# Transformer block with state-space mixer, pooling branch and gated convolutional feed-forward

A Trainium2 kernel in Tile, and a series of changes to it. Each change is traced through the code, then its result is given.

The kernel runs most of its large matrix products as seven-product Strassen-type block products: `Forms` builds the operand combinations, `split` stores each as a high and a low float32r part, and `wino_pair` accumulates three TensorE products per combination in PSUM banks of tag "g". The state-space part loops over 8 chunks and 4 groups, with `front` of the next pair issued before `back` of the current one. ScalarE evaluates the table functions, VectorE and GpSimd do most of the elementwise work, and SyncE issues the DMAs between DRAM tiles and SBUF. Tile derives every semaphore from the accesses in the code, and each tag's `bufs` count limits how many of its tiles are live. Pools opened on stacks are closed between phases so that later phases can use their space.

## The inputs

The reference program's inputs, by name, type and shape:

~~~text
x: float32 [1, 1024, 1024]
c: float32 [1, 1024]
w_ada: float32 [1, 1024, 6144]
b_ada: float32 [1, 6144]
g_norm1: float32 [1, 1024]
w_in: float32 [1, 1024, 8224]
ssd_conv_w: float32 [1, 4, 3072]
ssd_conv_b: float32 [1, 3072]
ssd_dt_bias: float32 [1, 32]
ssd_a_log: float32 [1, 32]
ssd_d: float32 [1, 32]
g_ssd_norm: float32 [1, 2048]
w_ssd_out: float32 [1, 2048, 1024]
w_pool_grp: float32 [1, 4, 256, 256]
pool_scale: float32 [1, 1024]
w_pool_out: float32 [1, 1024, 1024]
w_out: float32 [1, 1024, 1024]
g_norm2: float32 [1, 1024]
w_ffn_in: float32 [1, 1024, 5632]
ffn_conv_w: float32 [1, 3, 2816]
ffn_conv_b: float32 [1, 2816]
w_ffn_out: float32 [1, 2816, 1024]
g_final: float32 [1024]
~~~

## The kernel

This version passes the check below.

~~~python
from contextlib import ExitStack
import numpy as np
import concourse.bass as bass
import concourse.tile as tile
from concourse import mybir
from concourse._compat import with_exitstack
F32 = mybir.dt.float32
F32R = mybir.dt.float32r
AF = mybir.ActivationFunctionType
ALU = mybir.AluOpType
AX = mybir.AxisListType
PSUM = bass.MemoryType.PSUM
P = 128
S = 1024
T = 512
NC = 8
G = 4
EPS = 1e-6
FH = 2816
NH = FH // P
Z0, X0, B0, C0, DT0, PI0, GT0 = 0, 2048, 4096, 4608, 5120, 5152, 6176
DT_AFTER = 13
POUT_AT = (3, 7, 11, 15, 19, 23, 27, 30)
def in_pairs():
    out = []
    for g in range(4):
        out.append((("B", g), ("C", g)))
    for i in range(8):
        out.append((("xs", 2 * i), ("xs", 2 * i + 1)))
    for i in range(8):
        out.append((("z", 2 * i), ("z", 2 * i + 1)))
        if i % 2 == 0:
            out.append((("p", i), ("p", i + 1)))
    for i in range(8):
        out.append((("g", 2 * i), ("g", 2 * i + 1)))
    return out
def in_column(t):
    kind, i = t
    return {"z": Z0, "xs": X0, "B": B0, "C": C0, "p": PI0, "g": GT0}[kind] + i * P
PCOL = {}
_at = 0
for _n, _w in (("b_ada", 48), ("g1", 8), ("cw", 96), ("cb", 24), ("d", 16), ("gs", 16), ("ps", 8),
               ("g2", 8), ("fw", 66), ("fb", 22), ("gf", 8), ("dtb", 1)):
    PCOL[_n] = _at
    _at += _w
NPRM = _at
MOD = {"shift1": 0, "scale1": 8, "gate1": 16, "shift2": 24, "scale2": 32, "gate2": 40}
@with_exitstack
def block_kernel(ctx, tc, xT, crow, wada, prm_d, alog, w_in, w_dt, w_grp, w_pout, w_sout, w_out, w_fin, w_fout,
                 cst, outT):
    nc = tc.nc
    V, A, PL, PE = nc.vector, nc.scalar, nc.gpsimd, nc.tensor
    def dram(name, shape):
        return tc.dram_tile(shape, F32, name=name)
    xbc_d = dram("xbc_d", [24, P, S])
    z_d = dram("z_d", [16, P, S])
    pool_d = dram("pool_d", [8, P, S])
    gate_d = dram("gate_d", [16, P, S])
    dt_d = dram("dt_d", [32, S])
    row_d = dram("row_d", [NC, 32, P])
    dtp_d = dram("dtp_d", [P, 4, 256])
    y_d = dram("y_d", [16, P, S])
    mix_d = dram("mix_d", [8, P, S])
    m_d = dram("m_d", [8, P, S])
    h1_d = dram("h1_d", [8, P, S])
    hid_d = dram("hid_d", [NH, P, S])
    ffn_d = dram("ffn_d", [8, P, S])
    const = ctx.enter_context(tc.tile_pool(name="const", bufs=1))
    ident = const.tile([P, P], F32, name="ident")
    tri = const.tile([P, P], F32, name="tri")
    ones = const.tile([P, P], F32, name="ones")
    rcnt = const.tile([P, 16], F32, name="rcnt")
    prm = const.tile([P, NPRM], F32, name="prm")
    mod = const.tile([P, 48], F32, name="mod")
    gs1 = const.tile([P, 8], F32, name="gs1")
    gs2 = const.tile([P, 8], F32, name="gs2")
    eps = const.tile([P, 1], F32, name="eps")
    cond_stack = ExitStack()
    cond = cond_stack.enter_context(tc.tile_pool(name="condp", bufs=1, side="right")).tile([P, 1024], F32, name="cond")
    V.memset(eps, EPS)
    def pcol(name, i=0):
        c = PCOL[name] + i
        return prm[:, c:c + 1]
    def mcol(name, i):
        c = MOD[name] + i
        return mod[:, c:c + 1]
    wp = ctx.enter_context(tc.tile_pool(name="wp", bufs=1))
    def split(dst, src, lo_eng=None):
        A.copy(dst[:, 0], src)
        (lo_eng or V).tensor_tensor(dst[:, 1], src, dst[:, 0].bitcast(F32), op=ALU.subtract)
    def load_w(wd, half):
        raws = []
        for b in range(2):
            r = wp.tile([P, 2, half * P], F32, name="wr", tag="wr", bufs=3, padded_shape=[P, 2, T])
            nc.sync.dma_start(r, wd[:, 2 * b:2 * b + 2])
            raws.append(r)
        return {"21": raws[0][:, 0], "11": raws[0][:, 1], "12": raws[1][:, 0], "22": raws[1][:, 1]}
    def wform(src, n):
        t = wp.tile([P, 2, n], F32R, name="wf", tag="wf", bufs=9, padded_shape=[P, 2, T])
        split(t, src)
        return t
    def wsum(a, b, op, n):
        t = wp.tile([P, n], F32, name="wsum", tag="ws", bufs=4, padded_shape=[P, T])
        PL.tensor_tensor(t, a, b, op=op)
        return t
    class Forms:
        def __init__(self, n, tmp, alloc1, alloc2):
            self.n, self.tmp, self.alloc = n, tmp, (alloc1, alloc2)
            self.f = {}
            self.order = tuple(range(n))
        def put(self, which, name, j, src, eng=None):
            t = self.alloc[which](name, j)
            split(t, src, eng)
            self.f[name, j] = t
        def first(self, j, x1, b22, eng=None):
            eng = eng or V
            b11, b12 = x1[:, :T], x1[:, T:]
            t1, t2 = self.tmp(), self.tmp()
            eng.tensor_tensor(t1, b12, b11, op=ALU.subtract)
            self.put(0, "11", j, b11)
            eng.tensor_tensor(t2, b22, t1, op=ALU.subtract)
            self.put(0, "T2", j, t2)
            self.put(0, "T1", j, t1)
        def second(self, j, x1, x2):
            b11, b12, b21, b22 = x1[:, :T], x1[:, T:], x2[:, :T], x2[:, T:]
            t3 = self.tmp()
            PL.tensor_tensor(t3, b22, b12, op=ALU.subtract)
            self.put(1, "T3", j, t3)
            self.put(1, "21", j, b21)
            self.put(1, "22", j, b22)
            PL.tensor_tensor(b11, b21, b11, op=ALU.subtract)
            PL.tensor_tensor(b11, b11, t3, op=ALU.subtract)
            self.put(1, "T4", j, b11)
    def form_alloc(pool):
        return lambda name, j: pool.tile([P, 2, T], F32R, name=f"x{name}_{j}", tag=f"x{name}_{j}")
    def wino_pair(ps, tmp, cfp, wd, forms, kouter=False, hook=None, cbufs=4):
        half = forms.n
        n = half * P
        raw = load_w(wd, half)
        s1 = wsum(raw["21"], raw["22"], ALU.add, n)
        s2 = wsum(s1, raw["11"], ALU.subtract, n)
        s3 = wsum(raw["11"], raw["21"], ALU.subtract, n)
        s4 = wsum(raw["12"], s2, ALU.subtract, n)
        bx, bz, bw = (ps.tile([P, T], F32, name=m, tag="g", bufs=6) for m in ("bx", "bz", "bw"))
        def go(bank, a, x, start):
            w = wform(a, n)
            for i, k in enumerate(forms.order):
                one(bank, w, x, k, start and i == 0, i == half - 1)
        def one(bank, w, x, k, start, stop):
            for i, (wi, xi) in enumerate(((0, 0), (0, 1), (1, 0))):
                PE.matmul(bank, w[:, wi, k * P:(k + 1) * P], forms.f[x, k][:, xi], start=start and i == 0,
                          stop=stop and i == 2, skip_group_check=True)
        c1 = cfp.tile([P, S], F32, name="cf", tag="cf", bufs=cbufs)
        c2 = cfp.tile([P, S], F32, name="cf", tag="cf", bufs=cbufs)
        hook = hook or (lambda fi, h, c: None)
        p1, u2, cc = tmp(), tmp(), tmp()
        if kouter:
            ws = [(bx, wform(raw["11"], n), "11"), (bz, wform(s2, n), "T2"), (bw, wform(s1, n), "T1")]
            for i, k in enumerate(forms.order):
                for bank, w, x in ws:
                    one(bank, w, x, k, i == 0, i == half - 1)
            A.copy(p1, bx)
        else:
            go(bx, raw["11"], "11", True)
            A.copy(p1, bx)
            go(bz, s2, "T2", True)
        V.tensor_tensor(u2, bz, p1, op=ALU.add)
        if not kouter:
            go(bw, s1, "T1", True)
        V.tensor_tensor(cc, bw, p1, op=ALU.add)
        go(bz, s3, "T3", False)
        V.tensor_tensor(c2[:, T:], bz, cc, op=ALU.add)
        hook(1, 1, c2)
        go(bx, raw["12"], "21", False)
        A.copy(c1[:, :T], bx)
        hook(0, 0, c1)
        go(bw, s4, "22", False)
        V.tensor_tensor(c1[:, T:], bw, u2, op=ALU.add)
        hook(0, 1, c1)
        go(bz, raw["22"], "T4", False)
        V.tensor_tensor(c2[:, :T], bz, p1, op=ALU.add)
        hook(1, 0, c2)
        return c1, c2
    def expln_set():
        ins = A.preload_act_table_set("natural_log_exp_and_others")
        tc.keep_in_program_order(ins)
        return ins
    def pool(name, **kw):
        return tc.tile_pool(name=name, bufs=1, reuse_waits="tile", **kw)
    def hsl(h):
        return slice(h * T, (h + 1) * T)
    psm = ctx.enter_context(pool("psm", space=PSUM))
    psa_stack = ExitStack()
    psa = psa_stack.enter_context(pool("psa", space=PSUM))
    xpool_stack = ExitStack()
    xpool = xpool_stack.enter_context(pool("xpool", side="right"))
    KO = (0, 4, 1, 5, 2, 6, 3, 7)
    nc.sync.dma_start(cond, crow.partition_broadcast(P))
    nc.sync.dma_start(ones, cst[:, 2 * P:3 * P])
    xt = [None] * 8
    for k in KO:
        t = xpool.tile([P, S], F32, name=f"x{k}")
        nc.sync.dma_start(t, xT[k])
        xt[k] = t
    A.activation(cond, cond, AF.Silu)
    nc.sync.dma_start(prm, prm_d)
    def ada(pool_, f, **kw):
        wt = pool_.tile([P, 1024], F32, name="wa", **kw)
        nc.sync.dma_start(wt, wada[f])
        V.tensor_tensor_reduce(out=wt, in0=wt, in1=cond, scale=1.0, scalar=0.0, op0=ALU.mult, op1=ALU.add,
                               accum_out=mod[:, f:f + 1])
    with pool("adap") as adap:
        rstd1 = adap.tile([P, S], F32, name="rstd1")
        ss = [psm.tile([P, T], F32, name="ss", tag="m", bufs=2) for _ in range(2)]
        for i, k in enumerate(KO):
            sq = adap.tile([P, S], F32, name="sq", tag="sq", bufs=2)
            A.activation(sq, xt[k], AF.Square)
            for h in range(2):
                PE.matmul(ss[h], ones, sq[:, hsl(h)], start=i == 0, stop=i == 7)
        with tc.issue_after(expln_set().ins):
            for h in range(2):
                A.activation(rstd1[:, hsl(h)], ss[h], AF.Ln, bias=eps, scale=1.0 / 1024)
            A.activation(rstd1, rstd1, AF.Exp, scale=-0.5)
        wdt = adap.tile([P, 8, 32], F32, name="wdt", tag="wdt")
        nc.sync.dma_start(wdt, w_dt)
        dps = [psm.tile([P, T], F32, name="ss", tag="m", bufs=2) for _ in range(2)]
        for i, k in enumerate(KO):
            for f in (8 + k, k):
                ada(adap, f, tag="wa", bufs=6)
            V.tensor_tensor(mod[:, k:k + 1], mod[:, k:k + 1], pcol("b_ada", k), op=ALU.add)
            V.tensor_scalar(mod[:, 8 + k:9 + k], mod[:, 8 + k:9 + k], pcol("b_ada", 8 + k), 1.0, op0=ALU.add,
                            op1=ALU.add)
            V.tensor_tensor(gs1[:, k:k + 1], mod[:, 8 + k:9 + k], pcol("g1", k), op=ALU.mult)
            (V if i < 3 else PL).tensor_tensor(xt[k], xt[k], rstd1, op=ALU.mult)
            A.activation(xt[k], xt[k], AF.Identity, bias=mcol("shift1", k), scale=gs1[:, k:k + 1])
            for h in range(2):
                PE.matmul(dps[h][:32], wdt[:, k], xt[k][:, hsl(h)], start=i == 0, stop=i == 7)
        dtr = adap.tile([32, S], F32, name="dtr", tag="dtr")
        for h in range(2):
            A.activation(dtr[:, hsl(h)], dps[h][:32], AF.Identity, bias=pcol("dtb")[:32])
        nc.sync.dma_start(dt_d, dtr)
    nc.sync.dma_start(ident, cst[:, 0:P])
    nc.sync.dma_start(tri, cst[:, P:2 * P])
    nc.sync.dma_start(rcnt, cst[:, 3 * P:3 * P + 16])
    xf_stack = ExitStack()
    xf1 = xf_stack.enter_context(pool("xf1"))
    xf2 = xf_stack.enter_context(pool("xf2"))
    def xtmp():
        return wp.tile([P, T], F32, name="xtmp", tag="ws", bufs=4)
    forms = Forms(4, xtmp, form_alloc(xf1), form_alloc(xf2))
    for j in range(4):
        forms.first(j, xt[j], xt[j + 4][:, T:])
    for j in range(4):
        forms.second(j, xt[j], xt[j + 4])
    xpool_stack.close()
    cfp_stack = ExitStack()
    cfp = cfp_stack.enter_context(pool("cfp", side="right"))
    evp = cfp_stack.enter_context(pool("evp", side="right"))
    def acct():
        return cfp.tile([P, S], F32, name="acc", tag="acc", bufs=2)
    def evt():
        return evp.tile([P, T], F32, name="ev", tag="ev", bufs=4)
    def conv(dst, src, wname, bname, i, taps):
        A.activation(dst, src, AF.Identity, bias=pcol(bname, i), scale=pcol(wname, i * taps + taps - 1))
        for k in range(1, taps):
            V.scalar_tensor_tensor(out=dst[:, k:], in0=src[:, :S - k], scalar=pcol(wname, i * taps + taps - 1 - k),
                                   in1=dst[:, k:], op0=ALU.mult, op1=ALU.add)
    def in_epilogue(t, c):
        kind, i = t
        if kind in ("B", "C", "xs"):
            ct = i if kind == "xs" else (16 if kind == "B" else 20) + i
            sl = i if kind == "xs" else 16 + 2 * i + (kind == "C")
            o = acct()
            conv(o, c, "cw", "cb", ct, 4)
            A.activation(o, o, AF.Silu)
            nc.sync.dma_start(xbc_d[sl], o)
        elif kind == "z":
            A.activation(c, c, AF.Silu)
            nc.sync.dma_start(z_d[i], c)
        elif kind == "g":
            A.activation(c, c, AF.Sigmoid)
            nc.sync.dma_start(gate_d[i], c)
        else:
            w = 2 << (i // 2)
            cur, d = c, 1
            while d < w:
                o = acct()
                (PL if i % 2 else V).tensor_tensor(o[:, d:], cur[:, d:], cur[:, :S - d], op=ALU.add)
                V.tensor_copy(o[:, :d], cur[:, :d])
                cur, d = o, d * 2
            e = evp.tile([P, 16], F32, name="edge", tag="edge", bufs=1)
            V.tensor_tensor(e[:, :w - 1], cur[:, :w - 1], rcnt[:, :w - 1], op=ALU.mult)
            V.tensor_tensor(e[:, :w - 1], e[:, :w - 1], c[:, :w - 1], op=ALU.subtract)
            V.scalar_tensor_tensor(out=cur[:, w - 1:], in0=cur[:, w - 1:], scalar=1.0 / w, in1=c[:, w - 1:],
                                   op0=ALU.mult, op1=ALU.subtract)
            V.tensor_copy(cur[:, :w - 1], e[:, :w - 1])
            nc.sync.dma_start(pool_d[i], cur)
    def dt_chain():
        dtn = cfp.tile([P, S], F32, name="dtn", tag="acc", bufs=2)
        nc.sync.dma_start(dtn[:32], dt_d)
        w = cfp.tile([P, 4, 256], F32, name="dtw", tag="cf", bufs=4)
        o = cfp.tile([P, 4, 256], F32, name="dto", tag="cf", bufs=4)
        x, te, t2, dt = (w[:, i] for i in range(4))
        a2, ld, dd, ee = (o[:, i] for i in range(4))
        tp = psm.tile([P, NC, 32], F32, name="tp", tag="m", bufs=2)
        for c in range(NC):
            PE.transpose(tp[:, c], dtn[:32, c * P:(c + 1) * P], ident[:32, :32])
        V.tensor_copy(x, tp.rearrange("p c h -> p (c h)"))
        V.scalar_tensor_tensor(out=te, in0=x, scalar=-1.0, in1=x, op0=ALU.mult, op1=ALU.min)
        A.activation(te, te, AF.Exp)
        V.tensor_scalar(t2, te, 2.0, None, op0=ALU.add)
        V.reciprocal(t2, t2)
        V.tensor_tensor(te, te, t2, op=ALU.mult)
        V.tensor_tensor(t2, te, te, op=ALU.mult)
        V.tensor_scalar(dt, t2, 1.0 / 17, 1.0 / 15, op0=ALU.mult, op1=ALU.add)
        for k in (13, 11, 9, 7, 5, 3):
            V.tensor_tensor(dt, dt, t2, op=ALU.mult)
            V.tensor_scalar(dt, dt, 1.0 / k, None, op0=ALU.add)
        V.tensor_tensor(dt, dt, t2, op=ALU.mult)
        V.scalar_tensor_tensor(out=dt, in0=dt, scalar=1.0, in1=te, op0=ALU.add, op1=ALU.mult)
        V.tensor_scalar(x, x, 0.0, None, op0=ALU.max)
        V.scalar_tensor_tensor(out=dt, in0=dt, scalar=2.0, in1=x, op0=ALU.mult, op1=ALU.add)
        an = t2[:, :32]
        nc.sync.dma_start(an, alog.partition_broadcast(P))
        A.activation(an, an, AF.Exp)
        da = te
        V.scalar_tensor_tensor(out=da.rearrange("p (c h) -> p c h", h=32), in0=dt.rearrange("p (c h) -> p c h", h=32),
                               scalar=-1.0, in1=an[:, None, :].broadcast_to([P, NC, 32]), op0=ALU.mult, op1=ALU.mult)
        acum = x
        pa = psm.tile([P, 256], F32, name="pa", tag="m", bufs=2)
        PE.matmul(pa, tri, da, start=True, stop=True)
        V.tensor_copy(acum, pa)
        pt = psm.tile([P, 256], F32, name="pt", tag="m", bufs=2)
        PE.matmul(pt, ones, da, start=True, stop=True)
        V.tensor_tensor(dd, pt, acum, op=ALU.subtract)
        V.tensor_scalar(dd, dd, 0.0, None, op0=ALU.min)
        A.activation(dd, dd, AF.Exp)
        A.activation(ee, pt, AF.Exp)
        V.tensor_tensor(dd, dd, dt, op=ALU.mult)
        V.tensor_scalar(dt, dt, 1e-38, None, op0=ALU.max)
        A.activation(ld, dt, AF.Ln)
        V.tensor_tensor(a2, acum, ld, op=ALU.subtract)
        nc.sync.dma_start(dtp_d, o)
        rowt = cfp.tile([P, NC, P], F32, name="rowt", tag="acc", bufs=2)
        for h in range(2):
            pr = psm.tile([32, 4, P], F32, name="pr", tag="m", bufs=2)
            for c in range(4):
                cc = 4 * h + c
                PE.transpose(pr[:, c], acum[:, cc * 32:(cc + 1) * 32], ident)
            V.tensor_copy(rowt[:32, 4 * h:4 * h + 4], pr)
        nc.sync.dma_start(row_d.rearrange("c h l -> h c l"), rowt[:32])
    ada_left = list(range(16, 48))
    for n, (ta, tb) in enumerate(in_pairs()):
        c1, c2 = wino_pair(psa, evt, cfp, w_in[n], forms, kouter=n == 0)
        in_epilogue(ta, c1)
        in_epilogue(tb, c2)
        if n == DT_AFTER:
            dt_chain()
        if n >= 1:
            ada(wp, ada_left.pop(0), tag="wr", bufs=3)
        if n == 30:
            ada(wp, ada_left.pop(0), tag="wr", bufs=3)
    V.tensor_tensor(mod[:, 16:], mod[:, 16:], prm[:, PCOL["b_ada"] + 16:PCOL["b_ada"] + 48], op=ALU.add)
    V.scalar_tensor_tensor(out=gs2, in0=mod[:, 32:40], scalar=1.0, in1=prm[:, PCOL["g2"]:PCOL["g2"] + 8],
                           op0=ALU.add, op1=ALU.mult)
    cfp_stack.close()
    cond_stack.close()
    xf_stack.close()
    psa_stack.close()
    pb_stack = ExitStack()
    xp = pb_stack.enter_context(pool("xp"))
    ssd_stack = ExitStack()
    sp = ssd_stack.enter_context(pool("sp", side="right"))
    pss = ssd_stack.enter_context(pool("pss", space=PSUM))
    lnexp = expln_set()
    def expln(*a, **k):
        with tc.issue_after(lnexp.ins):
            A.activation(*a, **k)
    dtp = sp.tile([P, 4, 256], F32, name="dtp")
    nc.sync.dma_start(dtp, dtp_d)
    state = [sp.tile([P, T], F32, name=f"state{g}") for g in range(G)]
    def front(c, g):
        cs = slice(c * P, (c + 1) * P)
        hs = slice(c * 32 + g * 8, c * 32 + g * 8 + 8)
        xs = sp.tile([P, 4, P], F32, name="xs", bufs=3)
        nc.sync.dma_start(xs, xbc_d[4 * g:4 * g + 4, :, cs].rearrange("j p l -> p j l"))
        bc = sp.tile([P, 2, P], F32, name="bc", bufs=3)
        nc.sync.dma_start(bc, xbc_d[16 + 2 * g:18 + 2 * g, :, cs].rearrange("j p l -> p j l"))
        row = sp.tile([P, 8, P], F32, name="row", bufs=2)
        nc.sync.dma_start(row, row_d[c, 8 * g:8 * g + 8].partition_broadcast(P))
        zs = sp.tile([P, 4, P], F32, name="zs", bufs=3)
        nc.sync.dma_start(zs, z_d[4 * g:4 * g + 4, :, cs].rearrange("j p l -> p j l"))
        bt, ct = bc[:, 0], bc[:, 1]
        cb = pss.tile([P, 3, P], F32, name="cb", tag="cb", bufs=2)
        PE.matmul(cb[:, 0], bt, ct, start=True, stop=True)
        xtp = pss.tile([P, 8, 64], F32, name="xtp", tag="tr")
        xv = xtp.rearrange("p h d -> p (h d)")
        for j in range(4):
            PE.transpose(xv[:, j * P:(j + 1) * P], xs[:, j], ident)
        xk = sp.tile([P, 8, 64], F32, name="xk", bufs=2)
        A.copy(xk, xtp)
        cbm = sp.tile([P, P], F32, name="cbm", bufs=2)
        V.tensor_tensor(cbm, cb[:, 0], tri, op=ALU.mult)
        e = sp.tile([P, 8, P], F32, name="e", bufs=2)
        for h in range(8):
            q = c * 32 + g * 8 + h
            V.tensor_scalar(e[:, h], row[:, h], dtp[:, 0, q:q + 1], dtp[:, 1, q:q + 1], op0=ALU.subtract, op1=ALU.min)
        expln(e, e, AF.Exp)
        V.tensor_tensor(e, e, cbm[:, None, :].broadcast_to([P, 8, P]), op=ALU.mult)
        yd = pss.tile([P, 4, P], F32, name="yd", tag="yd")
        for h in range(8):
            o = 64 * (h % 2)
            PE.matmul(yd[o:o + 64, h // 2], xk[:, h], e[:, h], start=True, stop=True, skip_group_check=True)
        er = yo = None
        if c:
            er = sp.tile([P, 4, P], F32, name="er", bufs=2)
            rv = row.rearrange("p (j i) l -> p i j l", i=2)
            for i in range(2):
                expln(er[64 * i:64 * i + 64], rv[64 * i:64 * i + 64, i], AF.Exp)
            yo = pss.tile([P, 4, P], F32, name="yo", tag="yo")
            for j in range(4):
                PE.matmul(yo[:, j], state[g][:, j * P:(j + 1) * P], ct, start=True, stop=True, skip_group_check=True)
        if c < NC - 1:
            PE.transpose(cb[:, 1], bt, ident)
            bk = sp.tile([P, P], F32, name="bk", bufs=2)
            A.copy(bk, cb[:, 1])
            xde = sp.tile([P, 8, 64], F32, name="xde", bufs=2)
            PL.tensor_tensor(xde, xk, dtp[:, 2, hs][:, :, None].broadcast_to([P, 8, 64]), op=ALU.mult)
            sn = pss.tile([P, T], F32, name="sn", tag="sn")
            PE.matmul(sn, bk, xde.rearrange("p h d -> p (h d)"), start=True, stop=True)
            if c:
                sv = state[g].rearrange("p (h d) -> p h d", d=64)
                PL.tensor_tensor(sv, sv, dtp[:, 3, hs][:, :, None].broadcast_to([P, 8, 64]), op=ALU.mult)
                V.tensor_tensor(state[g], sn, state[g], op=ALU.add)
            else:
                A.copy(state[g], sn)
        return cs, g, xs, zs, cb, yd, yo, er
    def back(cs, g, xs, zs, cb, yd, yo, er):
        yv = sp.tile([P, 4, P], F32, name="yv", bufs=3)
        for j in range(4):
            V.scalar_tensor_tensor(out=yv[:, j], in0=xs[:, j], scalar=pcol("d", 4 * g + j), in1=yd[:, j],
                                   op0=ALU.mult, op1=ALU.add)
        if yo is not None:
            V.tensor_tensor(er, yo, er, op=ALU.mult)
            PL.tensor_tensor(yv, yv, er, op=ALU.add)
        PL.tensor_tensor(yv, yv, zs, op=ALU.mult)
        sq = sp.tile([P, 4, P], F32, name="sq", bufs=1)
        A.activation(sq, yv, AF.Square)
        for j in range(4):
            PE.matmul(cb[:, 2], ones, sq[:, j], start=j == 0, stop=j == 3, skip_group_check=True)
        rs = sp.tile([P, P], F32, name="rs", bufs=2)
        expln(rs, cb[:, 2], AF.Ln, bias=eps, scale=1.0 / 512)
        expln(rs, rs, AF.Exp, scale=-0.5)
        V.tensor_tensor(yv, yv, rs[:, None, :].broadcast_to([P, 4, P]), op=ALU.mult)
        nc.sync.dma_start(y_d[4 * g:4 * g + 4, :, cs].rearrange("j p l -> p j l"), yv)
    def half_tile():
        return wp.tile([P, T], F32, name="ht", tag="ws", bufs=4)
    def pool_gemms():
        pb = []
        for g in range(4):
            px = {}
            for k in range(2):
                raw = wp.tile([P, S], F32, name="wr", tag="wr", bufs=3)
                nc.sync.dma_start(raw, pool_d[2 * g + k])
                for h in range(2):
                    px[k, h] = wform(raw[:, hsl(h)], T)
            wr = wp.tile([P, T], F32, name="wr", tag="wr", bufs=3, padded_shape=[P, 2 * T])
            nc.sync.dma_start(wr, w_grp[g])
            wv = wform(wr, T).rearrange("p s (k f) -> p s k f", k=2)
            for f in range(2):
                o = xp.tile([P, 2, 2, T], F32R, name=f"pb{2 * g + f}", tag=f"pb{2 * g + f}")
                for h in range(2):
                    q = psm.tile([P, T], F32, name="q", tag="m", bufs=2)
                    n = 0
                    for k in range(2):
                        for wi, xi in ((0, 0), (0, 1), (1, 0)):
                            PE.matmul(q, wv[:, wi, k, f * P:(f + 1) * P], px[k, h][:, xi], start=n == 0, stop=n == 5)
                            n += 1
                    pf = half_tile()
                    A.mul(pf, q, pcol("ps", 2 * g + f))
                    split(o[:, h], pf)
                pb.append(o)
                yield
        for j in range(4):
            raw = load_w(w_pout[j], 4)
            wq = {k: wform(raw[k], T) for k in ("11", "12", "21", "22")}
            for f, lo, hi in ((j, "11", "12"), (j + 4, "21", "22")):
                for h in range(2):
                    gb = half_tile()
                    nc.sync.dma_start(gb, gate_d[8 + f, :, hsl(h)])
                    q = psm.tile([P, T], F32, name="q", tag="m", bufs=2)
                    n = 0
                    for k in range(8):
                        wt = wq[lo if k < 4 else hi]
                        ks = slice((k % 4) * P, (k % 4 + 1) * P)
                        for wi, xi in ((0, 0), (0, 1), (1, 0)):
                            PE.matmul(q, wt[:, wi, ks], pb[k][:, h, xi], start=n == 0, stop=n == 23)
                            n += 1
                    V.tensor_tensor(gb, q, gb, op=ALU.mult)
                    nc.sync.dma_start(mix_d[f, :, hsl(h)], gb)
                    yield
    work = pool_gemms()
    for _ in range(4):
        next(work)
    todo = [(c, g) for c in range(NC) for g in range(G)]
    pend = front(*todo[0])
    for _ in range(4):
        next(work)
    for n in range(32):
        nxt = front(*todo[n + 1]) if n < 31 else None
        back(*pend)
        pend = nxt
        if n in POUT_AT:
            next(work, None)
    ssd_stack.close()
    ps2 = ctx.enter_context(pool("ps2", space=PSUM))
    ev2 = ctx.enter_context(pool("ev2", side="right"))
    cf2 = ctx.enter_context(pool("cf2", side="right"))
    xg1 = ctx.enter_context(pool("xg1", side="right"))
    for _ in work:
        pass
    pb_stack.close()
    xg2 = ctx.enter_context(pool("xg2"))
    total = ev2.tile([P, S], F32, name="total")
    def cf():
        return cf2.tile([P, S], F32, name="cf", tag="cf", bufs=5)
    def hacc():
        return cf2.tile([P, T], F32, name="hacc", tag="hacc", bufs=2)
    def etmp():
        return ev2.tile([P, T], F32, name="etmp", tag="ev", bufs=4)
    def load_forms(src, pairs, fix=None, have=None):
        fm = Forms(len(pairs), etmp, form_alloc(xg1), form_alloc(xg2))
        have = have or {}
        for j, (ka, kb) in enumerate(pairs):
            if ka in have:
                fm.first(j, have[ka], have[kb][:, T:])
                continue
            x1 = cf()
            nc.sync.dma_start(x1, src[ka])
            b22 = etmp()
            nc.sync.dma_start(b22, src[kb, :, T:])
            if fix:
                fix(x1, ka)
                fix(b22, kb)
            fm.first(j, x1, b22)
        for j, (ka, kb) in enumerate(pairs):
            if ka in have:
                fm.second(j, have[ka], have[kb])
                continue
            x1, x2 = cf(), cf()
            nc.sync.dma_start(x1, src[ka])
            nc.sync.dma_start(x2, src[kb])
            if fix:
                fix(x1, ka)
                fix(x2, kb)
            fm.second(j, x1, x2)
        return fm
    def ygain(t, k):
        A.mul(t, t, pcol("gs", k))
    have = {}
    for pn in range(2):
        forms = load_forms(y_d, [(8 * pn + j, 8 * pn + 4 + j) for j in range(4)], fix=ygain)
        for j in range(4):
            def merge(fi, h, c):
                f = j + 4 * fi
                ga, mx = hacc(), hacc()
                nc.sync.dma_start(ga, gate_d[f, :, hsl(h)])
                nc.sync.dma_start(mx, (mix_d if pn == 0 else m_d)[f, :, hsl(h)])
                V.tensor_tensor(c[:, hsl(h)], c[:, hsl(h)], ga, op=ALU.mult)
                V.tensor_tensor(c[:, hsl(h)], c[:, hsl(h)], mx, op=ALU.add)
                if pn == 0 or j < 3:
                    nc.sync.dma_start(m_d[f, :, hsl(h)], c[:, hsl(h)])
            cs = wino_pair(ps2, etmp, cf2, w_sout[j, pn], forms, hook=merge, cbufs=5)
    have = {3: cs[0], 7: cs[1]}
    def sumsq(h, c, first):
        if first:
            A.activation(total[:, hsl(h)], c, AF.Square)
        else:
            q = hacc()
            A.activation(q, c, AF.Square)
            PL.tensor_tensor(total[:, hsl(h)], total[:, hsl(h)], q, op=ALU.add)
    def to_rstd(last):
        for h in (1, 0):
            q = psm.tile([P, T], F32, name="ss", tag="m", bufs=2)
            PE.matmul(q, ones, total[:, hsl(h)], start=True, stop=False)
            for i, t in enumerate(last[h]):
                s = hacc()
                A.activation(s, t, AF.Square)
                PE.matmul(q, ones, s, start=False, stop=i == len(last[h]) - 1)
            A.activation(total[:, hsl(h)], q, AF.Ln, bias=eps, scale=1.0 / 1024)
            A.activation(total[:, hsl(h)], total[:, hsl(h)], AF.Exp, scale=-0.5)
    forms = load_forms(m_d, [(j, j + 4) for j in range(4)], have=have)
    for j in range(4):
        def residual(fi, h, c):
            f = j + 4 * fi
            xr = hacc()
            nc.sync.dma_start(xr, xT[f, :, hsl(h)])
            V.scalar_tensor_tensor(out=c[:, hsl(h)], in0=c[:, hsl(h)], scalar=mcol("gate1", f), in1=xr, op0=ALU.mult,
                                   op1=ALU.add)
            nc.sync.dma_start(h1_d[f, :, hsl(h)], c[:, hsl(h)])
            if j < 3:
                sumsq(h, c[:, hsl(h)], j == 0 and ((fi == 1 and h == 1) or (fi == 0 and h == 0)))
        cs = wino_pair(ps2, etmp, cf2, w_out[j], forms, hook=residual, cbufs=5)
    to_rstd({h: [c[:, hsl(h)] for c in cs] for h in range(2)})
    forms = Forms(4, etmp, form_alloc(xg1), form_alloc(xg2))
    src = {}
    def norm2(j):
        t = []
        for i, k in enumerate((j, j + 4)):
            q = cs[i] if j == 3 else cf()
            if j < 3:
                nc.sync.dma_start(q, h1_d[k])
            for h in (1, 0):
                (V if (h == 1 or i == 0) else PL).tensor_tensor(q[:, hsl(h)], q[:, hsl(h)], total[:, hsl(h)],
                                                                op=ALU.mult)
                A.activation(q[:, hsl(h)], q[:, hsl(h)], AF.Identity, bias=mcol("shift2", k), scale=gs2[:, k:k + 1])
            t.append(q)
        src[j] = t
        forms.first(j, t[0], t[1][:, T:])
    norm2(3)
    for j in (0, 1, 2):
        norm2(j)
        jj = 3 if j == 0 else j - 1
        forms.second(jj, *src[jj])
    forms.second(2, *src[2])
    forms.order = (3, 0, 1, 2)
    for j in range(NH):
        val, gate = wino_pair(ps2, etmp, cf2, w_fin[j], forms, kouter=j == 0, cbufs=5)
        o = cf()
        conv(o, gate, "fw", "fb", j, 3)
        A.activation(o, o, AF.Silu)
        V.tensor_tensor(o, o, val, op=ALU.mult)
        nc.sync.dma_start(hid_d[j], o)
    panels = [list(range(0, 4)), list(range(4, 8)), list(range(8, 11))]
    for pn, kp in enumerate(panels):
        forms = load_forms(hid_d, [(2 * k, 2 * k + 1) for k in kp])
        keep = []
        for j in range(4):
            def outer(fi, h, c):
                f = j + 4 * fi
                ch = c[:, hsl(h)]
                if pn == 0:
                    nc.sync.dma_start(ffn_d[f, :, hsl(h)], ch)
                    return
                pr = hacc()
                nc.sync.dma_start(pr, ffn_d[f, :, hsl(h)])
                if pn == 1:
                    hr = hacc()
                    nc.sync.dma_start(hr, h1_d[f, :, hsl(h)])
                    V.tensor_tensor(ch, ch, pr, op=ALU.add)
                    V.scalar_tensor_tensor(out=ch, in0=ch, scalar=mcol("gate2", f), in1=hr, op0=ALU.mult, op1=ALU.add)
                    nc.sync.dma_start(ffn_d[f, :, hsl(h)], ch)
                    return
                V.scalar_tensor_tensor(out=ch, in0=ch, scalar=mcol("gate2", f), in1=pr, op0=ALU.mult, op1=ALU.add)
                if j < 3:
                    sumsq(h, ch, j == 0 and ((fi == 1 and h == 1) or (fi == 0 and h == 0)))
                    nc.sync.dma_start(ffn_d[f, :, hsl(h)], ch)
            cs = wino_pair(ps2, etmp, cf2, w_fout[j, :, 16 * P * pn:16 * P * pn + 4 * len(kp) * P].rearrange(
                "p (b n) -> p b n", b=4), forms, hook=outer, cbufs=5)
    to_rstd({h: [c[:, hsl(h)] for c in cs] for h in range(2)})
    for j in (3, 0, 1, 2):
        for i, f in enumerate((j, j + 4)):
            q = cs[i] if j == 3 else (xg1 if i == 0 else xg2).tile(
                [P, S], F32, name=f"fin{f}", tag=("x11_%d" if i == 0 else "x21_%d") % j)
            if j < 3:
                nc.sync.dma_start(q, ffn_d[f])
            for h in (1, 0):
                V.scalar_tensor_tensor(out=q[:, hsl(h)], in0=q[:, hsl(h)], scalar=pcol("gf", f), in1=total[:, hsl(h)],
                                       op0=ALU.mult, op1=ALU.mult)
            nc.sync.dma_start(outT[f], q)
def _cols(v, w=1):
    return v.reshape(-1, P, w).transpose(1, 0, 2).reshape(P, -1)
def _blocks(w, fpairs, kpairs):
    kt = w.reshape(-1, P, w.shape[1])
    k1 = [a for a, _ in kpairs]
    k2 = [b for _, b in kpairs]
    out = np.empty((len(fpairs), P, 4, len(kpairs), P), w.dtype)
    for n, (f1, f2) in enumerate(fpairs):
        for b, (ks, f) in enumerate(((k1, f2), (k1, f1), (k2, f1), (k2, f2))):
            out[n, :, b] = kt[ks, :, f:f + P].transpose(1, 0, 2)
    return out.reshape(len(fpairs), P, 4, -1)
def kernel(**inputs):
    import concourse.bacc as _bacc
    from concourse.bass_utils import run_bass_kernel_spmd as _run
    a = {k: np.asarray(v) for k, v in inputs.items()}
    l = {k: v[0] for k, v in a.items() if k not in ("x", "c", "g_final")}
    std = [(j, j + 4) for j in range(4)]
    fstd = [(j * P, (j + 4) * P) for j in range(4)]
    prm = np.zeros((P, NPRM), np.float32)
    for name, v in (
        ("b_ada", _cols(l["b_ada"])), ("g1", _cols(l["g_norm1"])), ("cw", _cols(l["ssd_conv_w"].T, 4)),
        ("cb", _cols(l["ssd_conv_b"])), ("d", _cols(np.repeat(l["ssd_d"], 64))), ("gs", _cols(l["g_ssd_norm"])),
        ("ps", _cols(l["pool_scale"])), ("g2", _cols(l["g_norm2"])), ("fw", _cols(l["ffn_conv_w"].T, 3)),
        ("fb", _cols(l["ffn_conv_b"])), ("gf", _cols(a["g_final"])),
    ):
        prm[:, PCOL[name]:PCOL[name] + v.shape[1]] = v
    prm[:32, PCOL["dtb"]] = l["ssd_dt_bias"]
    cst = np.zeros((P, 3 * P + 16), np.float32)
    cst[:, :P] = np.eye(P)
    cst[:, P:2 * P] = np.triu(np.ones((P, P)))
    cst[:, 2 * P:3 * P] = 1.0
    cst[:, 3 * P:] = 1.0 / np.arange(1, 17, dtype=np.float32)
    fout = np.concatenate(
        [_blocks(l["w_ffn_out"], fstd, [(2 * k, 2 * k + 1) for k in ks]).reshape(4, P, -1)
         for ks in (range(0, 4), range(4, 8), range(8, 11))], axis=2)
    arrays = {
        "xT": np.ascontiguousarray(a["x"][0].T).reshape(8, P, S),
        "crow": a["c"][0],
        "wada": np.ascontiguousarray(l["w_ada"].T).reshape(48, P, 1024),
        "prm": prm,
        "alog": l["ssd_a_log"],
        "w_in": _blocks(l["w_in"], [(in_column(p), in_column(q)) for p, q in in_pairs()], std),
        "w_dt": np.ascontiguousarray(l["w_in"][:, DT0:DT0 + 32].reshape(8, P, 32).transpose(1, 0, 2)),
        "w_grp": np.ascontiguousarray(l["w_pool_grp"].reshape(4, 2, P, 256).transpose(0, 2, 1, 3)).reshape(4, P, T),
        "w_pout": _blocks(l["w_pool_out"], fstd, std),
        "w_sout": np.stack([_blocks(l["w_ssd_out"], fstd, [(8 * p + j, 8 * p + 4 + j) for j in range(4)])
                            for p in range(2)], axis=1),
        "w_out": _blocks(l["w_out"], fstd, std),
        "w_fin": _blocks(l["w_ffn_in"], [(j * P, FH + j * P) for j in range(NH)], std),
        "w_fout": fout,
        "cst": cst,
    }
    nc = _bacc.Bacc("TRN2", target_bir_lowering=False, num_devices=1)
    feed, args = {}, []
    for name, v in arrays.items():
        feed[f"in_{name}_dram"] = np.ascontiguousarray(v)
        args.append(nc.dram_tensor(f"in_{name}_dram", v.shape, F32, kind="ExternalInput").ap())
    args.append(nc.dram_tensor("out_0_dram", (8, P, S), F32, kind="ExternalOutput").ap())
    with tile.TileContext(nc) as tc:
        block_kernel(tc, *args)
    r = _run(nc, [feed], core_ids=[0])
    got = r.results[0]["out_0_dram"]
    return np.ascontiguousarray(np.asarray(got).reshape(1024, S).T).reshape(1, S, 1024)
~~~

## The check

Each version is built for the chip and then run in the instruction-level simulator with its race detector on. The run must end, and the outputs must be finite and agree with the reference within bounds. A version can fail by a data race (a PSUM bank conflict among them), a semaphore race, a deadlock, NaN or inf, wrong values, a read of memory that it has not written, or a refusal by the build. The simulator fills memory that was never written with NaN and refuses most reads of bytes that still belong to an earlier tile. Tile gives a tile its slot at its first write; tiles of one tag take their slots in the order in which the code first writes them, while other ready work may be reordered; a deadlock over slots is found when the kernel is built.

## Change 1, to the kernel above

~~~diff
--- before.py
+++ after.py
@@ -181,10 +181,6 @@
         V.tensor_tensor(c2[:, :T], bz, p1, op=ALU.add)
         hook(1, 0, c2)
         return c1, c2
-    def expln_set():
-        ins = A.preload_act_table_set("natural_log_exp_and_others")
-        tc.keep_in_program_order(ins)
-        return ins
     def pool(name, **kw):
         return tc.tile_pool(name=name, bufs=1, reuse_waits="tile", **kw)
     def hsl(h):
@@ -217,16 +213,16 @@
             A.activation(sq, xt[k], AF.Square)
             for h in range(2):
                 PE.matmul(ss[h], ones, sq[:, hsl(h)], start=i == 0, stop=i == 7)
-        with tc.issue_after(expln_set().ins):
-            for h in range(2):
-                A.activation(rstd1[:, hsl(h)], ss[h], AF.Ln, bias=eps, scale=1.0 / 1024)
-            A.activation(rstd1, rstd1, AF.Exp, scale=-0.5)
+        for h in range(2):
+            A.activation(rstd1[:, hsl(h)], ss[h], AF.Ln, bias=eps, scale=1.0 / 1024)
+        A.activation(rstd1, rstd1, AF.Exp, scale=-0.5)
         wdt = adap.tile([P, 8, 32], F32, name="wdt", tag="wdt")
-        nc.sync.dma_start(wdt, w_dt)
         dps = [psm.tile([P, T], F32, name="ss", tag="m", bufs=2) for _ in range(2)]
         for i, k in enumerate(KO):
             for f in (8 + k, k):
                 ada(adap, f, tag="wa", bufs=6)
+            if i == 1:
+                nc.sync.dma_start(wdt, w_dt)
             V.tensor_tensor(mod[:, k:k + 1], mod[:, k:k + 1], pcol("b_ada", k), op=ALU.add)
             V.tensor_scalar(mod[:, 8 + k:9 + k], mod[:, 8 + k:9 + k], pcol("b_ada", 8 + k), 1.0, op0=ALU.add,
                             op1=ALU.add)
@@ -372,10 +368,6 @@
     ssd_stack = ExitStack()
     sp = ssd_stack.enter_context(pool("sp", side="right"))
     pss = ssd_stack.enter_context(pool("pss", space=PSUM))
-    lnexp = expln_set()
-    def expln(*a, **k):
-        with tc.issue_after(lnexp.ins):
-            A.activation(*a, **k)
     dtp = sp.tile([P, 4, 256], F32, name="dtp")
     nc.sync.dma_start(dtp, dtp_d)
     state = [sp.tile([P, T], F32, name=f"state{g}") for g in range(G)]
@@ -405,7 +397,7 @@
         for h in range(8):
             q = c * 32 + g * 8 + h
             V.tensor_scalar(e[:, h], row[:, h], dtp[:, 0, q:q + 1], dtp[:, 1, q:q + 1], op0=ALU.subtract, op1=ALU.min)
-        expln(e, e, AF.Exp)
+        A.activation(e, e, AF.Exp)
         V.tensor_tensor(e, e, cbm[:, None, :].broadcast_to([P, 8, P]), op=ALU.mult)
         yd = pss.tile([P, 4, P], F32, name="yd", tag="yd")
         for h in range(8):
@@ -416,7 +408,7 @@
             er = sp.tile([P, 4, P], F32, name="er", bufs=2)
             rv = row.rearrange("p (j i) l -> p i j l", i=2)
             for i in range(2):
-                expln(er[64 * i:64 * i + 64], rv[64 * i:64 * i + 64, i], AF.Exp)
+                A.activation(er[64 * i:64 * i + 64], rv[64 * i:64 * i + 64, i], AF.Exp)
             yo = pss.tile([P, 4, P], F32, name="yo", tag="yo")
             for j in range(4):
                 PE.matmul(yo[:, j], state[g][:, j * P:(j + 1) * P], ct, start=True, stop=True, skip_group_check=True)
@@ -449,8 +441,8 @@
         for j in range(4):
             PE.matmul(cb[:, 2], ones, sq[:, j], start=j == 0, stop=j == 3, skip_group_check=True)
         rs = sp.tile([P, P], F32, name="rs", bufs=2)
-        expln(rs, cb[:, 2], AF.Ln, bias=eps, scale=1.0 / 512)
-        expln(rs, rs, AF.Exp, scale=-0.5)
+        A.activation(rs, cb[:, 2], AF.Ln, bias=eps, scale=1.0 / 512)
+        A.activation(rs, rs, AF.Exp, scale=-0.5)
         V.tensor_tensor(yv, yv, rs[:, None, :].broadcast_to([P, 4, P]), op=ALU.mult)
         nc.sync.dma_start(y_d[4 * g:4 * g + 4, :, cs].rearrange("j p l -> p j l"), yv)
     def half_tile():
~~~

The change deletes `expln_set`, the table preload and the `issue_after` ordering around the Ln and Exp activations, and moves the load of `wdt` inside the `KO` loop. Two things are to be checked: whether each Ln and Exp still runs with a table set that holds its function, and whether every matmul into `dps` reads `wdt` after the DMA from `w_dt` has written it.

Each Ln and Exp remains an `A.activation` call. The Trainium skill's page "ScalarE: Activation LUTs" states that a pass of the compiler back end puts a table load before every activation that needs one. Without the preload, the loads stand where that pass puts them, so every Ln and Exp still has its function in the active set. This place holds.

The loop over `KO = (0, 4, 1, 5, 2, 6, 3, 7)` issues two matmuls per trip, `PE.matmul(dps[h][:32], wdt[:, k], xt[k][:, hsl(h)], start=i == 0, stop=i == 7)`. The one line that fills `wdt` now stands under `if i == 1:`.

In trip `i == 0`, with `k` equal to 0, both matmuls read `wdt[:, 0]`, 32 fp32 values per partition, before that line is reached. Tile takes dependencies from the order of the accesses in the code. The two matmuls therefore have no write to wait for, and the DMA of the next trip becomes a write after their read. They read bytes of `wdt` that no instruction has written.

Verdict: it reads memory that it has not written, or goes out of bounds.

Result: the version read memory that it had not written, or went out of bounds.

~~~text
RuntimeError: Attempt to read data for sbuf tensor wdt_160 (id: 33) accessed memory that's uninitialized
~~~

## Change 2, to the kernel above

~~~diff
--- before.py
+++ after.py
@@ -181,6 +181,15 @@
         V.tensor_tensor(c2[:, :T], bz, p1, op=ALU.add)
         hook(1, 0, c2)
         return c1, c2
+    def newton(r, ms, tmp):
+        V.scalar_tensor_tensor(out=tmp, in0=ms, scalar=-0.5, in1=r, op0=ALU.mult, op1=ALU.mult)
+        V.tensor_tensor(tmp, tmp, r, op=ALU.mult)
+        V.scalar_tensor_tensor(out=r, in0=tmp, scalar=1.5, in1=r, op0=ALU.add, op1=ALU.mult)
+    def rsqrt(r, ss, n, ms, tmp, act):
+        act(ms, ss, AF.Identity, bias=eps, scale=1.0 / n)
+        act(r, ms, AF.Ln)
+        act(r, r, AF.Exp, scale=-0.5)
+        newton(r, ms, tmp)
     def expln_set():
         ins = A.preload_act_table_set("natural_log_exp_and_others")
         tc.keep_in_program_order(ins)
@@ -219,8 +228,8 @@
                 PE.matmul(ss[h], ones, sq[:, hsl(h)], start=i == 0, stop=i == 7)
         with tc.issue_after(expln_set().ins):
             for h in range(2):
-                A.activation(rstd1[:, hsl(h)], ss[h], AF.Ln, bias=eps, scale=1.0 / 1024)
-            A.activation(rstd1, rstd1, AF.Exp, scale=-0.5)
+                ms = adap.tile([P, 2, T], F32, name="ms", tag="sq", bufs=2)
+                rsqrt(rstd1[:, hsl(h)], ss[h], 1024, ms[:, 0], ms[:, 1], A.activation)
         wdt = adap.tile([P, 8, 32], F32, name="wdt", tag="wdt")
         nc.sync.dma_start(wdt, w_dt)
         dps = [psm.tile([P, T], F32, name="ss", tag="m", bufs=2) for _ in range(2)]
~~~

The change computes `rstd1` through a new `rsqrt`, which adds a Newton step to the Ln/Exp result and takes scratch from tag "sq". Two things are to be checked: whether each `ms` tile takes its "sq" slot only after the matmuls have read the squares there, and whether `newton` leaves `r * (1.5 - 0.5 * ms * r * r)` in `rstd1`.

The squares `sq` and the new `ms` tiles share tag "sq" with `bufs=2`, and both take 4096 bytes per partition. Eight squares come first, so the two `ms` tiles follow in the slots of the squares for `i` 6 and 7. The first write of each is `act(ms, ss, AF.Identity, bias=eps, scale=1.0 / n)`. It reads `ss[h]`, whose accumulation ends with the matmul of `i == 7`. A slot is free once both matmuls on its square are done, and those matmuls wait for nothing in `rsqrt`. No circle forms, and no square is overwritten before it is read.

With `ms` equal to `ss / 1024 + eps`, Ln and then Exp with `scale=-0.5` put an estimate of the inverse root in `r`. The first line of `newton` makes `tmp` equal to `-0.5 * ms * r`. The second multiplies by `r`, giving `-0.5 * ms * r * r`. The third writes `(tmp + 1.5) * r` back to `r`, a half of `rstd1`. Each operation is elementwise on equal positions, and the products with `xt[k]` come after both halves.

Verdict: it passes the check.

Result: the version passed the check.

## Change 3, on top of change 2

~~~diff
--- before.py
+++ after.py
@@ -121,16 +121,18 @@
             eng.tensor_tensor(t2, b22, t1, op=ALU.subtract)
             self.put(0, "T2", j, t2)
             self.put(0, "T1", j, t1)
-        def second(self, j, x1, x2):
-            b11, b12, b21, b22 = x1[:, :T], x1[:, T:], x2[:, :T], x2[:, T:]
-            t3 = self.tmp()
-            PL.tensor_tensor(t3, b22, b12, op=ALU.subtract)
+        def second(self, j, x2):
+            b21, b22 = x2[:, :T], x2[:, T:]
+            f11, ft2 = self.f["11", j].bitcast(F32), self.f["T2", j].bitcast(F32)
+            t2, t3, t4 = self.tmp(), self.tmp(), self.tmp()
+            PL.tensor_tensor(t2, ft2[:, 0], ft2[:, 1], op=ALU.add)
+            PL.tensor_tensor(t3, t2, f11[:, 0], op=ALU.subtract)
+            PL.tensor_tensor(t3, t3, f11[:, 1], op=ALU.subtract)
             self.put(1, "T3", j, t3)
             self.put(1, "21", j, b21)
             self.put(1, "22", j, b22)
-            PL.tensor_tensor(b11, b21, b11, op=ALU.subtract)
-            PL.tensor_tensor(b11, b11, t3, op=ALU.subtract)
-            self.put(1, "T4", j, b11)
+            PL.tensor_tensor(t4, b21, t2, op=ALU.subtract)
+            self.put(1, "T4", j, t4)
     def form_alloc(pool):
         return lambda name, j: pool.tile([P, 2, T], F32R, name=f"x{name}_{j}", tag=f"x{name}_{j}")
     def wino_pair(ps, tmp, cfp, wd, forms, kouter=False, hook=None, cbufs=4):
@@ -260,7 +262,7 @@
     for j in range(4):
         forms.first(j, xt[j], xt[j + 4][:, T:])
     for j in range(4):
-        forms.second(j, xt[j], xt[j + 4])
+        forms.second(j, xt[j + 4])
     xpool_stack.close()
     cfp_stack = ExitStack()
     cfp = cfp_stack.enter_context(pool("cfp", side="right"))
@@ -400,7 +402,7 @@
         zs = sp.tile([P, 4, P], F32, name="zs", bufs=3)
         nc.sync.dma_start(zs, z_d[4 * g:4 * g + 4, :, cs].rearrange("j p l -> p j l"))
         bt, ct = bc[:, 0], bc[:, 1]
-        cb = pss.tile([P, 3, P], F32, name="cb", tag="cb", bufs=2)
+        cb = pss.tile([P, 2, P], F32, name="cb", tag="cb")
         PE.matmul(cb[:, 0], bt, ct, start=True, stop=True)
         xtp = pss.tile([P, 8, 64], F32, name="xtp", tag="tr")
         xv = xtp.rearrange("p h d -> p (h d)")
@@ -443,9 +445,9 @@
                 V.tensor_tensor(state[g], sn, state[g], op=ALU.add)
             else:
                 A.copy(state[g], sn)
-        return cs, g, xs, zs, cb, yd, yo, er
-    def back(cs, g, xs, zs, cb, yd, yo, er):
-        yv = sp.tile([P, 4, P], F32, name="yv", bufs=3)
+        return g, xs, zs, yd, yo, er
+    def back(ms, g, xs, zs, yd, yo, er):
+        yv = sp.tile([P, 4, P], F32, name="yv", bufs=6)
         for j in range(4):
             V.scalar_tensor_tensor(out=yv[:, j], in0=xs[:, j], scalar=pcol("d", 4 * g + j), in1=yd[:, j],
                                    op0=ALU.mult, op1=ALU.add)
@@ -456,12 +458,15 @@
         sq = sp.tile([P, 4, P], F32, name="sq", bufs=1)
         A.activation(sq, yv, AF.Square)
         for j in range(4):
-            PE.matmul(cb[:, 2], ones, sq[:, j], start=j == 0, stop=j == 3, skip_group_check=True)
-        rs = sp.tile([P, P], F32, name="rs", bufs=2)
-        expln(rs, cb[:, 2], AF.Ln, bias=eps, scale=1.0 / 512)
-        expln(rs, rs, AF.Exp, scale=-0.5)
-        V.tensor_tensor(yv, yv, rs[:, None, :].broadcast_to([P, 4, P]), op=ALU.mult)
-        nc.sync.dma_start(y_d[4 * g:4 * g + 4, :, cs].rearrange("j p l -> p j l"), yv)
+            PE.matmul(ms[:, g], ones, sq[:, j], start=j == 0, stop=j == 3, skip_group_check=True)
+        return yv
+    def finish(c, ms, yvs):
+        cs = slice(c * P, (c + 1) * P)
+        m, r, t = (sp.tile([P, 4, P], F32, name=n, bufs=1) for n in ("nm", "nr", "nt"))
+        rsqrt(r, ms, 512, m, t, expln)
+        for g in range(G):
+            V.tensor_tensor(yvs[g], yvs[g], r[:, g, None, :].broadcast_to([P, 4, P]), op=ALU.mult)
+            nc.sync.dma_start(y_d[4 * g:4 * g + 4, :, cs].rearrange("j p l -> p j l"), yvs[g])
     def half_tile():
         return wp.tile([P, T], F32, name="ht", tag="ws", bufs=4)
     def pool_gemms():
@@ -517,8 +522,13 @@
         next(work)
     for n in range(32):
         nxt = front(*todo[n + 1]) if n < 31 else None
-        back(*pend)
+        if n % 4 == 0:
+            ms = pss.tile([P, 4, P], F32, name="ms", tag="ms")
+            yvs = []
+        yvs.append(back(ms, *pend))
         pend = nxt
+        if n % 4 == 3:
+            finish(n // 4, ms, yvs)
         if n in POUT_AT:
             next(work, None)
     ssd_stack.close()
@@ -554,15 +564,13 @@
             fm.first(j, x1, b22)
         for j, (ka, kb) in enumerate(pairs):
             if ka in have:
-                fm.second(j, have[ka], have[kb])
+                fm.second(j, have[kb])
                 continue
-            x1, x2 = cf(), cf()
-            nc.sync.dma_start(x1, src[ka])
+            x2 = cf()
             nc.sync.dma_start(x2, src[kb])
             if fix:
-                fix(x1, ka)
                 fix(x2, kb)
-            fm.second(j, x1, x2)
+            fm.second(j, x2)
         return fm
     def ygain(t, k):
         A.mul(t, t, pcol("gs", k))
@@ -596,8 +604,7 @@
                 s = hacc()
                 A.activation(s, t, AF.Square)
                 PE.matmul(q, ones, s, start=False, stop=i == len(last[h]) - 1)
-            A.activation(total[:, hsl(h)], q, AF.Ln, bias=eps, scale=1.0 / 1024)
-            A.activation(total[:, hsl(h)], total[:, hsl(h)], AF.Exp, scale=-0.5)
+            rsqrt(total[:, hsl(h)], q, 1024, hacc(), hacc(), A.activation)
     forms = load_forms(m_d, [(j, j + 4) for j in range(4)], have=have)
     for j in range(4):
         def residual(fi, h, c):
@@ -630,8 +637,8 @@
     for j in (0, 1, 2):
         norm2(j)
         jj = 3 if j == 0 else j - 1
-        forms.second(jj, *src[jj])
-    forms.second(2, *src[2])
+        forms.second(jj, src[jj][1])
+    forms.second(2, src[2][1])
     forms.order = (3, 0, 1, 2)
     for j in range(NH):
         val, gate = wino_pair(ps2, etmp, cf2, w_fin[j], forms, kouter=j == 0, cbufs=5)
~~~

The change rebuilds the operands of `second` from stored forms, batches the norm of four groups into `finish`, and uses `rsqrt` there and in `to_rstd`. Two things are to be checked: whether `f11` and `ft2` reproduce the values that "T3" and "T4" need, and whether each group's sum in the shared PSUM tile `ms` stays intact until `finish` reads it.

`first` stores "11" from `b11` and "T2" from `b22 - (b12 - b11)`. `split` keeps a high part in `[:, 0]` and the remainder in `[:, 1]`, so their sum restores each value up to the rounding of the low part. Hence `t2` is `b22 - b12 + b11`, `t3` is `b22 - b12`, and `t4` is `b21 - b11 - (b22 - b12)`, as in the replaced lines. Each `second(j, ...)` follows its `first(j, ...)`; `norm2(3)` and `norm2(0)` precede `second(3, ...)`. The three scratch tiles fit the four slots of "ws" or "ev".

`ms` holds 512 fp32 columns, one bank. The Trainium skill's page "PSUM — Partial Sum Buffer" states that a starting matmul clears the written bits of the whole bank but not the data. Only an open group could be harmed. `sq` has `bufs=1`, so the next Square waits until four matmuls have read the last one, and groups cannot interleave.

`finish` reads `ms` after the fourth group, and the next `ms` waits for that read. Six `yv` slots cover the four tiles held. `cb` drops to one slot, but `back` no longer uses it, so the next `cb` waits only for accesses inside `front`. In `to_rstd` the two `hacc` tiles of `rsqrt` reuse the slots of the two squares, which the matmuls into `q` have read by then. The six tags of `pss` plus two "m" slots make eight banks.

Verdict: it passes the check.

Result: the version passed the check.

## Change 4, on top of change 3

~~~diff
--- before.py
+++ after.py
@@ -19,6 +19,7 @@
 FH = 2816
 NH = FH // P
 Z0, X0, B0, C0, DT0, PI0, GT0 = 0, 2048, 4096, 4608, 5120, 5152, 6176
+BIG = 3e38
 DT_AFTER = 13
 POUT_AT = (3, 7, 11, 15, 19, 23, 27, 30)
 def in_pairs():
@@ -350,7 +351,7 @@
         V.tensor_tensor(dd, dd, dt, op=ALU.mult)
         V.tensor_scalar(dt, dt, 1e-38, None, op0=ALU.max)
         A.activation(ld, dt, AF.Ln)
-        V.tensor_tensor(a2, acum, ld, op=ALU.subtract)
+        V.tensor_tensor(a2, ld, acum, op=ALU.subtract)
         nc.sync.dma_start(dtp_d, o)
         rowt = cfp.tile([P, NC, P], F32, name="rowt", tag="acc", bufs=2)
         for h in range(2):
@@ -415,9 +416,9 @@
         e = sp.tile([P, 8, P], F32, name="e", bufs=2)
         for h in range(8):
             q = c * 32 + g * 8 + h
-            V.tensor_scalar(e[:, h], row[:, h], dtp[:, 0, q:q + 1], dtp[:, 1, q:q + 1], op0=ALU.subtract, op1=ALU.min)
-        expln(e, e, AF.Exp)
-        V.tensor_tensor(e, e, cbm[:, None, :].broadcast_to([P, 8, P]), op=ALU.mult)
+            expln(e[:, h], row[:, h], AF.Exp, bias=dtp[:, 0, q:q + 1])
+        V.scalar_tensor_tensor(out=e, in0=e, scalar=BIG, in1=cbm[:, None, :].broadcast_to([P, 8, P]), op0=ALU.min,
+                               op1=ALU.mult)
         yd = pss.tile([P, 4, P], F32, name="yd", tag="yd")
         for h in range(8):
             o = 64 * (h % 2)
~~~

The change stores `a2` as `ld` minus `acum`, passes it as the bias of a per-head Exp on `row`, and replaces the clamp before Exp by a min with `BIG` after it. Two things are to be checked: whether the bias `dtp[:, 0]` gives the exponent `row - acum + ld`, and whether every entry of `e` is finite when multiplied by `cbm`.

`expln(e[:, h], row[:, h], AF.Exp, bias=dtp[:, 0, q:q + 1])` adds its bias to the input, and `dtp[:, 0]` is now `ld - acum`. On partition s and column l the exponent is `acum[l] - acum[s] + ld[s]`. This is the wanted sum, and the first place holds.

`acum` is a running sum of `-dt * exp(a_log)`, so it falls with l. Where l is at least s, the exponent is at most `ld`. Exp, however, covers all 128 by 128 entries, and where l is below s the difference `acum[l] - acum[s]` is positive. The version it starts from capped the exponent at `ld` before Exp. Now nothing stands before it. fp32 overflows above 88.72, and with `dt` of 0.69 and `exp(a_log)` of 2, 65 steps pass that. `BIG` has work only for results above 3e38, at the edge of that overflow.

So Exp writes inf into `e` before the VectorE min runs, and the check fails a version on inf. The next line would hide it by arithmetic, since the min gives 3e38 and `tri` makes `cbm` zero there, but the inf has already been written.

Verdict: it produces NaN or inf.

Result: the version produced NaN or inf.

~~~text
NonfiniteError: dt.float32@row_5319_set:[[1024, 128], [1, 128]]_acted has 6080 nonfinite elements, 37.109375%
~~~
